# A change to a kernel

A Trainium2 kernel in Tile for eight cores. Each change is traced through the code before it is run; then its result is given, and at the end why.

## The inputs

From the reference program:

~~~python
D_MODEL = 1024
BATCH = 1
SEQ = 1024
DEPTH = 1
GRID_W = 64
CTX_LEN = 256
EPS = 1e-6
RG_WIDTH = D_MODEL
RG_BLOCKS = 16
RG_BLOCK = RG_WIDTH // RG_BLOCKS
RG_C = 8.0
CONV_W = 4
CONV_PAD_LEFT = 2
ML_WIDTH = D_MODEL
ML_HEADS = 4
ML_HEAD_DIM = ML_WIDTH // ML_HEADS
ML_QKV_BLOCK = 4
ML_CHUNK = 64
N_IN = 2 * RG_WIDTH + 2 * ML_WIDTH + 2 * D_MODEL
D_FF = int(math.ceil(8 * D_MODEL / 3 / 256)) * 256
kernel_name = "hybrid_rglru_mlstm_dit_block"
~~~

## The kernel

This version passes the check below. Parts that the changes do not touch are left out, as marked.

~~~python
from contextlib import ExitStack
import ml_dtypes
import numpy as np
import concourse.bass as bass
import concourse.tile as tile
from concourse import mybir
BF = mybir.dt.bfloat16
F32 = mybir.dt.float32
FR = mybir.dt.float32r
AF = mybir.ActivationFunctionType
ALU = mybir.AluOpType
AX = mybir.AxisListType
# ... lines 13 to 17 left out
NEG = -1.0e30
NJ = 11
D_FF = 2816
def input_shard_spec():
# ... lines 22 to 31 left out
        "ml_norm_g": (None, ALL),
        "ml_skip": (None, ALL),
# ... lines 34 to 41 stand in the diff
        f32[d, :, 0:128] = ok
        f32[d, 127 if d == 0 else 0, 128:256] = 1.0
        p = np.array([0, 1] + [2 + n for n in range(8)]) if d == 0 else np.array([1, 0] + [9 - n for n in range(8)])
        before = p[:, None] < p[None, :]
# ... lines 46 to 53 stand in the diff
    sb[:, 128:256] = 1.0
    sb[:, 256:288] = (i[:, None] // 4) == np.arange(32)[None, :]
    return f32.reshape(256, -1), b16.reshape(256, -1).astype(bf), idf, sb.astype(bf)
def kernel(tc, ins, outs):
    nc = tc.nc
    V, S, P, T, Y = nc.vector, nc.scalar, nc.gpsimd, nc.tensor, nc.sync
    pid = nc.partition_id()
    d = pid % 2
    par = (pid // 2) * 2 + (1 - d)
# ... lines 63 to 68 left out
    with es:
        ps = es.enter_context(tc.psum_pool(name="ps", bufs=8))
        K = es.enter_context(tc.sbuf_pool(name="keep", bufs=1))
        es.enter_context(tc.manual_schedule(engines={ET.PE, ET.Activation, ET.DVE, ET.Pool}))
        A = es.enter_context(tc.sbuf_pool(name="arena", bufs=1))
        def bank(dt=F32, shape=None):
            return ps.tile(shape or [128, 512], dt, name="bank", tag="bank")
        def at(kb, shape, dt, name, bufs=None):
            return A.tile(shape, dt, name=name, offset=int(kb * 1024), bufs=bufs)
        def exchange(dst, src, stream, **pat):
            with tc.collective(replica_groups=GROUP, shared_outs=[dst], sems=1, stream=stream) as cc:
                (r,) = cc.sems
                inc = cc.remote_dma_broadcast_einops(dst, src, remote_sem=r, **pat)
                cc.wait_inc(r, inc, acquire=[dst])
        hp = pid // 2
        cst = K.tile([128, 288], BF, name="cst")
        S.dma_start(out=cst[:], in_=t_cs[:, :])
        identb, onesb, bmask = cst[:, 0:128], cst[:, 128:256], cst[:, 256:288]
# ... lines 87 to 92 left out
        rgw = at(41, [128, 2, 2, 128], BF, "rgw")
        V.memset(rgw[:], 0.0)
        epsf = K.tile([128, 1], F32, name="epsf")
        V.memset(epsf[:], EPS)
        ss = K.tile([128, 3], F32, name="ss")
        V.memset(ss[:], 1.0)
        onesf = K.tile([128, 128], F32, name="onesf")
        V.memset(onesf[:], 1.0)
        S.dma_start(out=va[0:8, :], in_=ins["c"][0].rearrange("(k p) -> k p", p=128))
# ... lines 102 to 108 stand in the diff
        wmv = ins["w_mod"][0].rearrange("(k p) n -> p k n", p=128)
        Y.dma_start(out=wmA[:], in_=wmv[:, :, bass.ds(pid * 256, 256)])
        Y.dma_start(out=va[16:18, :], in_=ins["b_mod"][0, bass.ds(pid * 256, 256)].rearrange("(k p) -> k p", p=128))
        Y.dma_start(out=va[18:26, :], in_=ins["norm1_g"][0].rearrange("(k p) -> k p", p=128))
        xa = at(0, [128, 10, 1024], BF, "xa")
        win = ins["w_in"][0].rearrange("(k p) n -> p k n", p=128)
        w1 = at(28, [128, 8, 256], BF, "w1")
        identf = K.tile([128, 128], F32, name="identf")
        for s in range(10):
            if s == 2:
                Y.dma_start(out=identf[:], in_=t_ci[:, :])
            if s == 4:
                Y.dma_start(out=w1[:], in_=win[:, :, bass.ds(hp * 256 + 2048, 256)])
            Y.dma_start(out=xa[:, s, :], in_=xv[8 * s : 8 * s + 8, :, :] if s < 8 else ins["ctx"][0, 128 * (s - 8) : 128 * (s - 7), :])
        w1r = at(156.25, [128, 8, 128], BF, "w1r")
        Y.dma_start(out=w1r[:], in_=win[:, :, bass.ds(pid * 128, 128)])
        Y.dma_start(out=vb[19:21, :], in_=ins["rg_lambda"][0])
        for b in range(2):
            Y.dma_start(out=vb[4 + 4 * b : 8 + 4 * b, :], in_=ins["ml_conv_w"][0, :, bass.ds(hp * 256 + b * 128, 128)])
        Y.dma_start(out=vb[13:15, :], in_=ins["ml_conv_b"][0, bass.ds(hp * 256, 256)].rearrange("(b n) -> b n", b=2))
# ... lines 129 to 135 left out
        for q, nm in enumerate(("ml_wq", "ml_wk", "ml_wv")):
            Y.dma_start(out=w4[:, q], in_=ins[nm][0, bass.ds(hp * 64, 64)].rearrange("(b n) i o -> (n i) b o", b=2))
        wgt = K.tile([128, 2, 2, 3, 2, 4], BF, name="wgt")
        for g, nm in enumerate(("ml_wi", "ml_wf")):
            for q in range(2):
                for b in range(2):
                    Y.dma_start(
                        out=wgt[:, g, q, :, b],
                        in_=ins[nm][0, q].rearrange("(q r) h -> r q h", q=3)[bass.ds(hp * 256 + 128 * b, 128)],
                    )
        for g, nm in enumerate(("rg_wa", "rg_wx")):
            for b in range(2):
                Y.dma_start(
                    out=rgw[b * 64 : b * 64 + 64, :, g, b * 64 : b * 64 + 64],
                    in_=ins[nm][0, :, b].rearrange("d i o -> i d o"),
                )
# ... lines 152 to 160 stand in the diff
        Y.dma_start(out=va2[12:20, :], in_=ins["final_norm_g"][:].rearrange("(k p) -> k p", p=128))
        ub = at(136, [128, 2, 1288], FR, "ub")
        rb = at(188.5, [128, 1288], BF, "rb")
        z8 = K.tile([128, 8], F32, name="z8")
        P.memset(z8[:], 0.0)
        for t in (ub[:, 0], ub[:, 1], rb[:]):
            P.tensor_copy(t[:, 0:2], z8[:, 0:2])
            P.tensor_copy(t[:, 1026:1029], z8[:, 0:3])
            P.tensor_copy(t[:, 1285:1288], z8[:, 0:3])
        pv = bank(BF, [128, 128])
        T.transpose(pv[:], va[:], identb)
        junk = at(173.25, [128, 1024], BF, "junk")
        V.scalar_tensor_tensor(junk[:], x_t[:], 1.0, x_t[:], op0=ALU.mult, op1=ALU.mult, accum_out=ss[:, 0:1])
# ... lines 174 to 176 left out
        S.activation(sil[:].rearrange("p k c -> p c k"), vA[:, 0:16].rearrange("p (c k) -> p c k", c=2), AF.Silu)
        mmine = K.tile([128, 5], F32, name="mmine")
        rs = mmine[:, 4:5]
        S.activation(rs, ss[:, 0:1], AF.Sqrt, scale=1.0 / 1024, bias=epsf[:])
# ... lines 181 to 192 left out
        gat32 = at(48, [128, 8, 1280], FR, "gat32")
        gat = at(88, [128, 8, 1280], BF, "gat")
        def xtile(s):
            pt = bank(BF, [128, 8, 128])
            for k in range(8):
                T.transpose(pt[:, k, :], xa[:, s, k * 128 : k * 128 + 128], identb)
            (V.tensor_copy if s % 2 else S.copy)(gat32[:, :, 128 * s : 128 * s + 128], pt[:])
# ... lines 200 to 203 left out
        P.dma_start(out=wmB[:], in_=wmv[:, :, bass.ds(pid * 512 + 2048, 512)])
        w2 = at(108, [128, 8, 4, 128], BF, "w2")
# ... lines 206 to 212 left out
        g1n, g2n, gfn = vA[:, 18:26], vA[:, 36:44], vA[:, 44:52]
        s1 = K.tile([128, 8, 2], F32, name="s1")
        for c in range(2):
            V.scalar_tensor_tensor(s1[:, :, c], mv[:, 8:16, c], 1.0, g1n, op0=ALU.add, op1=ALU.mult)
        shb = K.tile([128, 8, 2], BF, name="shb")
        wl = at(116, [128, 8, 384], FR, "wl")
        wc = at(128, [128, 8, 256], FR, "wc")
        wcr = at(169.25, [128, 8, 128], FR, "wcr")
# ... lines 221 to 226 left out
        rsb = at(183.5, [128, 1280], F32, "rsb")
# ... lines 228 to 232 left out
        pb = bank()
# ... lines 234 to 236 left out
        bias = K.tile([128, 3, 2], F32, name="bias")
        V.tensor_copy(bias[:, 0:2], pb[:, 0:4].rearrange("p (j c) -> p j c", c=2))
        def gat_scale(eng, k):
            eng.tensor_tensor(gat[:, k, :], gat32[:, k, :], rsb[:], op=ALU.mult)
        def evac(o, hh):
            n = 256 if hh == 2 else 512
            t = at(191.25, [128, 512], F32, "ev", bufs=2)
            V.tensor_tensor(t[:, 0:n], o[:, 0:n], rsb[:, 512 * hh : 512 * hh + n], op=ALU.mult)
            return t[:, 0:n]
        def proj(b, hh):
            n = 256 if hh == 2 else 512
            o = bank()
            for k in range(8):
                w = wl[:, k, b * 128 : b * 128 + 128] if hh < 2 else wc[:, k, b * 128 : b * 128 + 128] if b < 2 else wcr[:, k, :]
                T.matmul(o[:, 0:n], w, gat32[:, k, 512 * hh : 512 * hh + n], start=(k == 0), stop=(k == 7))
            t = evac(o, hh)
            bi = bias[:, b, (1 if hh == 2 else 0) : (2 if hh == 2 else 1)]
            if hh == 2:
                dst = ub[:, b, 1029:1285] if b < 2 else rb[:, 1029:1285]
                S.activation(dst, t, AF.Identity, bias=bi)
            elif b < 2:
                S.activation(ub[:, b, 2 + 512 * hh : 2 + 512 * hh + 512], t, AF.Identity, bias=bi)
            else:
                dst = rb[:, 2:1026].rearrange("p (r c) -> p c r", c=64)[:, 32 * hh : 32 * hh + 32, :]
                S.activation(dst, t.rearrange("p (c r) -> p c r", r=16), AF.Identity, bias=bi)
        proj(0, 0)
        for s in range(6, 8):
# ... lines 264 to 324 stand in the diff
                        None,
# ... lines 326 to 355 stand in the diff
            if len(sent) > 1:
                tc.add_manual_dep(
# ... lines 358 to 360 left out
        def mat(kb, nm, name):
            t = at(kb, [128, 8, 1024], BF, name)
            for h in range(4):
# ... lines 364 to 370 stand in the diff
            for g in range(2):
                bulk(t[:, :, g, :], fsrc[:, :, g * D_FF + 256 * j : g * D_FF + 256 * j + 256])
            wfi[j] = t
        gofs = [8, 16, 24, 32, 40, 112]
        wfo = {}
        def ffn_out(j):
            n = 4 if j < 5 else 2
            t = at(gofs[j], [128, n, 1024], BF, f"wfo{j}")
            for a in range(0, n, 2):
                r0 = 512 * j + 128 * a
# ... lines 381 to 387 stand in the diff
            for j in range(4):
                T.matmul(o[:, 0:n], cdr[:, j, :] if i == 0 else cdm[:, i - 1, j, :], buf[:, base + j : base + j + n], start=(j == 0), stop=(j == 3))
# ... lines 390 to 413 stand in the diff
        gpm = K.tile([128, 8, 10, 2], F32, name="gpm")
# ... lines 415 to 430 stand in the diff
                T.matmul(pb2[:, 2 * b : 2 * b + 2], w2[:, k, b, :], shb[:, k, :], start=(k == 0), stop=(k == 7))
# ... lines 432 to 436 left out
        thr = [big[:, 0, :], big[:, 2, :]]
        thi = [big[:, 1, :], big[:, 3, :]]
# ... lines 439 to 450 stand in the diff
        xs = at(130.5, [128, 1024], BF, "xs")
        P.tensor_scalar(xs[:], xcb[:].rearrange("p b t -> p (b t)")[:, bass.ds(d * 1280 + 256, 1024)], ngh[:, 1:2], None, op0=ALU.mult)
        kw = at(178.4375, [128, 10, 256], BF, "kw")
        def do_qt(b, hh):
            o = bank()
            T.matmul(o[:], mqk[:, b, :], xc[:, b, 256 + 512 * hh : 768 + 512 * hh], start=True, stop=True)
            V.tensor_copy(qt[:, b, 512 * hh : 512 * hh + 512], o[:])
        def do_vx(cc):
# ... lines 459 to 467 stand in the diff
                c = 2 * cc + c2
# ... lines 469 to 495 stand in the diff
        fx = K.tile([128, 10], F32, name="fx")
# ... lines 497 to 504 stand in the diff
        S.activation(dum[:], epsf[:], AF.Exp)
        li = K.tile([128, 10], F32, name="li")
# ... lines 507 to 518 stand in the diff
        totb = K.tile([10, 128], F32, name="totb")
        V.tensor_copy(totb[:], o[0:10, 0:128])
        do_vx(0)
        o2 = bank()
        T.matmul(o2[:, 0:10], tri, lf[:], start=True, stop=False)
        T.matmul(o2[:, 0:10], totb[:], bef, start=False, stop=True)
        xrb = at(132.5, [128, 1280], BF, "xrb")
        for seg in (2, 0, 1):
            o, n = conv(rb[:], 0, seg)
            p0 = segpos[seg]
            S.activation(xrb[:, p0 : p0 + n], o[:, 0:n], AF.Identity, bias=rgcb)
        Bc = K.tile([128, 10], F32, name="Bc")
# ... lines 531 to 557 stand in the diff
        V.tensor_scalar(Mp[:], Mp[:], 0.0, None, op0=ALU.max)
        Mi = K.tile([128, 10], F32, name="Mi")
        V.tensor_tensor(Mi[:], Mp[:], Mend[:], op=ALU.max)
        Mt = K.tile([128, 10], F32, name="Mt")
        V.tensor_tensor(Mt[:], Mp[:], Ml[:], op=ALU.max)
        nMt = K.tile([128, 10], F32, name="nMt")
        V.tensor_scalar(nMt[:], Mt[:], -1.0, None, op0=ALU.mult)
        D = K.tile([128, 4, 10], F32, name="D")
        V.tensor_tensor(D[:, 1], Gc[:], Mi[:], op=ALU.subtract)
        V.tensor_tensor(D[:, 0], Mp[:], Mt[:], op=ALU.subtract)
# ... lines 568 to 587 stand in the diff
            for n in range(4):
                c = 2 + 4 * hh + n
                S.activation(W[:, 4 * hh + n, :], o[:, n * 128 : (n + 1) * 128], AF.Exp, bias=Gc[:, c : c + 1])
            sc = bank()
            for n in range(4):
                c = 4 * hh + n
                for b in range(2):
                    T.matmul(
                        sc[:, n * 128 : (n + 1) * 128],
                        xc[:, b, 256 + c * 128 : 256 + (c + 1) * 128],
                        qt[:, b, c * 128 : (c + 1) * 128],
# ... lines 599 to 637 stand in the diff
            Cp, Cn = Cs[(i + 1) % 2], Cs[i % 2]
            if i < 9:
                for b in range(2):
                    o = bank()
                    T.matmul(o[:, 0:257], kwf[:, bass.ds(n * 256 + b * 128, 128)], vxf[:, bass.ds(n * 257, 257)], start=True, stop=True)
                    if i == 0:
                        V.tensor_copy(Cn[:, b, :], o[:, 0:257])
                    else:
                        V.scalar_tensor_tensor(Cn[:, b, :], Cp[:, b, :], D[:, 3, bass.ds(n, 1)], o[:, 0:257], op0=ALU.mult, op1=ALU.add)
            if i >= 2:
                m = n - 2
                oi = bank()
                T.matmul(oi[:, 0:257], PTf[:, bass.ds(m * 128, 128)], vxf[:, bass.ds(n * 257, 257)], start=True, stop=False)
                for b in range(2):
                    T.matmul(oi[:, 0:257], qtb[:, b, bass.ds(m * 128, 128)], Cp[:, b, :], start=False, stop=(b == 1))
                dn = K.tile([128, 1], F32, name="dn", bufs=2)
                V.scalar_tensor_tensor(dn[:], oi[:, 256:257], -1.0, D[:, 2, bass.ds(n, 1)], op0=ALU.mult, op1=ALU.max)
                V.tensor_tensor(dn[:], dn[:], oi[:, 256:257], op=ALU.max)
                V.reciprocal(dn[:], dn[:])
# ... lines 657 to 684 stand in the diff
        V.scalar_tensor_tensor(s2[:], mvB[:, 16:24, 0], 1.0, g2n, op0=ALU.add, op1=ALU.mult)
# ... lines 686 to 696 stand in the diff
        ag = at(177.0, [128, 4, 2], F32, "ag")
# ... lines 698 to 702 left out
        S.activation(hr[:], ag[:, :, 1], AF.Sqrt, bias=epsf[:])
# ... lines 704 to 708 left out
        for h in range(2):
            o = bank(BF, [128, 4, 128])
            for m in range(4):
                mm = 4 * h + m
                T.transpose(o[:, m, :], hn[:, mm // 2, (mm % 2) * 128 : (mm % 2) * 128 + 128], identb)
            V.tensor_tensor(yml[:, 4 * h : 4 * h + 4, :], o[:], bal[:, 4 * h : 4 * h + 4, 0, :], op=ALU.mult)
            V.tensor_tensor(yml[:, 4 * h : 4 * h + 4, :], yml[:, 4 * h : 4 * h + 4, :], bal[:, 4 * h : 4 * h + 4, 1, :], op=ALU.add)
        mix = at(136.0, [128, 8, 128], BF, "mix")
        mrg = at(138.0, [128, 8, 128], F32, "mrg")
        for h in range(2):
            o = bank()
# ... lines 720 to 727 stand in the diff
            o = bank()
            for m in range(4):
                mm = 4 * h + m
# ... lines 731 to 737 stand in the diff
        x1 = at(154.25, [128, 8, 128], F32, "x1")
        sqb = at(158.25, [128, 8, 128], BF, "sqb")
        osum = bank()
        for mm in range(9):
            if mm < 8:
                h, m = divmod(mm, 4)
                if m == 0:
                    o = bank()
                for k in range(8):
                    T.matmul(o[:, m * 128 : (m + 1) * 128], wo[:, k, mm * 128 : (mm + 1) * 128], mix[:, k, :], start=(k == 0), stop=(k == 7))
                V.scalar_tensor_tensor(x1[:, mm, :], o[:, m * 128 : (m + 1) * 128], gate1h[:, mm : mm + 1], xT[:, mm, :], op0=ALU.mult, op1=ALU.add)
                S.activation(sqb[:, mm, :], x1[:, mm, :], AF.Square)
            if mm > 0:
                T.matmul(osum[:, 0:128], onesb, sqb[:, mm - 1, :], start=(mm == 1), stop=(mm == 8))
        ffn_out(3)
        ffn_out(4)
        r2 = at(176.25, [128, 128], F32, "r2")
        S.activation(r2[:], osum[:, 0:128], AF.Sqrt, scale=1.0 / 1024, bias=epsf[:])
        V.reciprocal(r2[:], r2[:])
        hT = at(160.25, [128, 8, 128], BF, "hT")
        for m in range(8):
            z = at(172.75, [128, 128], F32, "z", bufs=3)
            V.scalar_tensor_tensor(z[:], x1[:, m, :], s2[:, m : m + 1], r2[:], op0=ALU.mult, op1=ALU.mult)
            S.activation(hT[:, m, :], z[:], AF.Identity, bias=sh2[:, m : m + 1])
        S.activation(dum[:], epsf[:], AF.Silu)
        act = at(162.25, [128, 2 * NJ, 128], BF, "act")
        for j in range(NJ):
# ... lines 765 to 771 left out
            S.activation(sg[:], o[:, 0:256], AF.Silu)
            V.tensor_tensor(act[:, 2 * j : 2 * j + 2, :].rearrange("p a t -> p (a t)"), sg[:], o[:, 256:512], op=ALU.mult)
        for j in range(6):
            if j not in wfo:
                ffn_out(j)
        S.activation(dum[:], epsf[:], AF.Sqrt)
        x2 = at(168.75, [128, 8, 128], F32, "x2")
# ... lines 779 to 797 stand in the diff
        fin = at(174.25, [128, 1024], BF, "fin")
        V.tensor_scalar(fin[:, 0:512], oT[0][:].rearrange("p a t -> p (a t)"), r3[:], None, op0=ALU.mult)
        S.activation(fin[:, 512:1024], oT[1][:].rearrange("p a t -> p (a t)"), AF.Copy, scale=r3[:])
        oall = at(48, [128, 8, 1024], BF, "oall")
        exchange(oall[:], fin[:], "out", repeat="R p f -> S p R f")
# ... lines 803 to 805 left out
~~~

## The check

Each version is built for the chip and then run in the instruction-level simulator with its race detector on. The run must end, and the outputs must be finite and agree with the reference within bounds. A version can fail by a data race, a semaphore race, a deadlock, NaN or inf, wrong values, a read of memory that it has not written, or a refusal by the build. The simulator fills memory that was never written with NaN and refuses most reads of bytes that still belong to an earlier tile. Tile gives a tile its slot at its first write; tiles of one tag take their slots in the order in which the code first writes them, while other ready work may be reordered; a deadlock over slots is found when the kernel is built. The race detector takes semaphore waits and drains, with what follows from them, as order. Queue order serves between TensorE's matmuls and transposes, except in the row-tile case below; on another engine it does not order a compute instruction's write after an earlier compute instruction's read, whatever the distance. It also counts as data races, when nothing orders them, two engines on one PSUM bank and 32-partition quadrant, reads included; two matmuls from different row tiles of one tiling mode into one bank and quadrant; and two Pool instructions in which different Q7 cores both read or both write the same 16 partitions, the cores being counted from each operand's start partition. A wait on an engine's compute instruction covers its earlier compute instructions. Most reads of SBUF or PSUM bytes last written under another tensor's name are refused, padding included.

## Change 1, to the kernel above

~~~diff
--- before.py
+++ after.py
@@ -34,8 +34,8 @@
     }
 def _consts():
     bf = ml_dtypes.bfloat16
-    f32 = np.zeros((2, 128, 128 + 128 + 100 + 10), np.float32)
-    b16 = np.zeros((2, 128, 1024), np.float32)
+    f32 = np.zeros((2, 128, 128 + 128 + 100 + 10 + 2), np.float32)
+    b16 = np.zeros((2, 128, 512), np.float32)
     i = np.arange(128)
     for d in range(2):
         ok = (i[:, None] <= i[None, :]) if d == 0 else (i[:, None] >= i[None, :])
@@ -46,8 +46,8 @@
         f32[d, :, 256:356] = np.where(before.T, 0.0, NEG).reshape(1, 100)
         f32[d, :10, 356:366] = before
         mst = np.where(ok, 0.0, NEG)
-        b16[d, :, 0:512] = np.tile(mst.T, (1, 4))
-        b16[d, :, 512:1024] = np.tile(mst, (1, 4))
+        f32[d, :, 366 + (1 - d)] = NEG
+        b16[d, :, :] = np.tile(mst, (1, 4))
     idf = np.eye(128, dtype=np.float32)
     sb = np.zeros((128, 128 + 128 + 32), np.float32)
     sb[:, 0:128] = np.eye(128)
@@ -102,7 +102,7 @@
         S.dma_start(out=va[8:16, :], in_=ins["c_ctx"][:].rearrange("(k p) -> k p", p=128))
         dum = K.tile([128, 1], F32, name="dum")
         S.activation(dum[:], epsf[:], AF.Silu)
-        x_t = K.tile([128, 1024], BF, name="x_t")
+        x_t = at(175.25, [128, 1024], BF, "x_t")
         xv = ins["x"][0].rearrange("(r c) e -> c r e", c=64)
         Y.dma_start(out=x_t[:], in_=xv[bass.ds(pid * 8, 8), :, :])
         wmA = at(24, [128, 8, 256], BF, "wmA")
@@ -152,9 +152,9 @@
         gbias = K.tile([128, 2], BF, name="gbias")
         Y.dma_start(out=gbias[:, 0:1], in_=ins["ml_bi"][0, 0, :].partition_broadcast(128))
         Y.dma_start(out=gbias[:, 1:2], in_=ins["ml_bf"][0, 0, :].partition_broadcast(128))
-        dcf = at(44, [128, 366], F32, "dcf")
+        dcf = at(44, [128, 368], F32, "dcf")
         Y.dma_start(out=dcf[:], in_=t_cf[bass.ds(d * 128, 128), :])
-        dcb = at(46, [128, 1024], BF, "dcb")
+        dcb = at(46, [128, 512], BF, "dcb")
         Y.dma_start(out=dcb[:], in_=t_cb[bass.ds(d * 128, 128), :])
         Y.dma_start(out=va2[0:4, :], in_=ins["b_mod"][0, bass.ds(pid * 512 + 2048, 512)].rearrange("(k p) -> k p", p=128))
         Y.dma_start(out=va2[4:12, :], in_=ins["norm2_g"][0].rearrange("(k p) -> k p", p=128))
@@ -264,61 +264,34 @@
             xtile(s)
         proj(1, 0)
         for s in range(8, 10):
-            S.activation(junk[:], xa[:, s, :], AF.Square, accum_out=ss[:, s - 7 : s - 6])
+            xtile(s)
+        for k in range(8):
+            S.activation(wc[:, k], w1[:, k], AF.Copy, scale=s1[:, k, 1:2])
+        for s in range(8, 10):
+            V.scalar_tensor_tensor(junk[:], xa[:, s, :], 1.0, xa[:, s, :], op0=ALU.mult, op1=ALU.mult, accum_out=ss[:, s - 7 : s - 6])
         rsc = K.tile([128, 2], F32, name="rsc")
         S.activation(rsc[:], ss[:, 1:3], AF.Sqrt, scale=1.0 / 1024, bias=epsf[:])
         V.reciprocal(rsc[:], rsc[:])
-        for s in range(8, 10):
-            xtile(s)
-        o = bank()
-        for r_ in range(2):
-            T.matmul(o[:, r_ * 128 : (r_ + 1) * 128], rsc[:, r_ : r_ + 1].to_broadcast([128, 128]), identf[:], start=True, stop=True)
-        S.copy(rsb[:, 1024:1280], o[:, 0:256])
-        for k in range(8):
-            S.activation(wc[:, k], w1[:, k], AF.Copy, scale=s1[:, k, 1:2])
-        S.activation(dum[:], epsf[:], AF.Silu)
-        for k in range(5):
-            gat_scale(P, k)
         pvb = bank(BF, [128, 128])
         T.transpose(pvb[:], vb[:], identb)
         vB = K.tile([128, 128], F32, name="vB")
         V.tensor_copy(vB[:], pvb[:])
         rgcb, mlcb = vB[:, 12:13], vB[:, 13:15]
-        proj(0, 1)
-        cdr = at(36, [128, 4, 128], BF, "cdr")
-        cdm = at(32, [128, 2, 4, 128], FR, "cdm")
-        for b in range(2):
-            for j in range(4):
-                V.tensor_scalar(cdm[:, b, j, :], identb, vB[:, 4 + 4 * b + j : 5 + 4 * b + j], None, op0=ALU.mult)
-        proj(1, 1)
         bdn = at(37, [128, 3, 2, 32, 4], BF, "bdn")
         for q in range(3):
             for b in range(2):
-                V.tensor_tensor(
+                P.tensor_tensor(
                     bdn[:, q, b],
                     w4[:, q, b, :].unsqueeze(1).to_broadcast([128, 32, 4]),
                     bmask.unsqueeze(2).to_broadcast([128, 32, 4]),
                     op=ALU.mult,
                 )
         bd = [[bdn[:, q, b].rearrange("p n o -> p (n o)") for b in range(2)] for q in range(3)]
-        proj(0, 2)
-        pb = bank()
-        for k in range(8):
-            T.matmul(pb[:, 0:2], w1r[:, k, :], shb[:, k, :], start=(k == 0), stop=(k == 7))
-        V.tensor_copy(bias[:, 2], pb[:, 0:2])
-        for k in range(8):
-            V.tensor_scalar(wl[:, k, 256:384], w1r[:, k], s1[:, k, 0:1], None, op0=ALU.mult)
-        pbt = bank(BF, [128, 6, 128])
-        for q in range(3):
-            for b in range(2):
-                T.transpose(pbt[:, 2 * q + b, :], bd[q][b], identb)
-        bdt = at(38.5, [128, 6, 128], BF, "bdt")
-        V.tensor_copy(bdt[:], pbt[:])
         wgo = K.tile([128, 3, 2, 4, 2, 2], BF, name="wgo")
         for g in range(2):
             for b in range(2):
                 for q in range(3):
-                    V.tensor_scalar(
+                    P.tensor_scalar(
                         wgo[:, q, b, :, :, g],
                         wgt[:, g, :, q, b].rearrange("p d h -> p h d"),
                         1.0 / 32 if q == 1 else 0.5,
@@ -326,30 +299,53 @@
                         op0=ALU.mult,
                     )
         wgf = wgo[:].rearrange("p q b h d g -> p q b (h d g)")
+        cdr = at(36, [128, 4, 128], BF, "cdr")
+        for j in range(4):
+            P.tensor_scalar(cdr[:, j, :], identb, vB[:, j : j + 1], None, op0=ALU.mult)
+        xT = K.tile([128, 8, 128], BF, name="xT")
+        P.tensor_copy(xT[:], gat32[:, :, bass.ds(pid * 128, 128)])
+        for k in range(6):
+            gat_scale(P, k)
+        proj(0, 1)
+        cdm = at(32, [128, 2, 4, 128], FR, "cdm")
+        for b in range(2):
+            for j in range(4):
+                V.tensor_scalar(cdm[:, b, j, :], identb, vB[:, 4 + 4 * b + j : 5 + 4 * b + j], None, op0=ALU.mult)
+        o = bank()
+        for r_ in range(2):
+            T.matmul(o[:, r_ * 128 : (r_ + 1) * 128], rsc[:, r_ : r_ + 1].to_broadcast([128, 128]), identf[:], start=True, stop=True)
+        S.copy(rsb[:, 1024:1280], o[:, 0:256])
+        S.activation(dum[:], epsf[:], AF.Silu)
+        proj(0, 2)
+        pbt = bank(BF, [128, 6, 128])
+        for q in range(3):
+            for b in range(2):
+                T.transpose(pbt[:, 2 * q + b, :], bd[q][b], identb)
+        bdt = at(38.5, [128, 6, 128], BF, "bdt")
+        V.tensor_copy(bdt[:], pbt[:])
+        proj(1, 1)
+        pb = bank()
+        for k in range(8):
+            T.matmul(pb[:, 0:2], w1r[:, k, :], shb[:, k, :], start=(k == 0), stop=(k == 7))
+        V.tensor_copy(bias[:, 2], pb[:, 0:2])
+        for k in range(8):
+            V.tensor_scalar(wl[:, k, 256:384], w1r[:, k], s1[:, k, 0:1], None, op0=ALU.mult)
         proj(1, 2)
         pg = bank()
         for b in range(2):
             T.matmul(pg[:, 32 * b : 32 * b + 16], bdt[:, b, :], wgf[:, 0, b, :], start=True, stop=False)
             T.matmul(pg[:, 32 * b : 32 * b + 16], bdt[:, 2 + b, :], wgf[:, 1, b, :], start=False, stop=True)
             T.matmul(pg[:, 32 * b + 16 : 32 * b + 32], bdt[:, 4 + b, :], wgf[:, 2, b, :], start=True, stop=True)
-        gxu = K.tile([128, 64], FR, name="gxu")
+        gxu = K.tile([128, 64], BF, name="gxu")
         V.tensor_copy(gxu[:], pg[:, 0:64])
         pqk = bank()
         for b in range(2):
             T.matmul(pqk[:, b * 128 : (b + 1) * 128], bdt[:, b, :], bdt[:, 2 + b, :], start=True, stop=True)
         mqk = at(40, [128, 2, 128], FR, "mqk")
         V.tensor_scalar(mqk[:], pqk[:, 0:256].rearrange("p (b n) -> p b n", b=2), 1.0 / 16, None, op0=ALU.mult)
-        bdv = at(43, [128, 2, 128], FR, "bdv")
-        for b in range(2):
-            V.tensor_copy(bdv[:, b, :], bd[2][b])
-        for j in range(4):
-            V.tensor_scalar(cdr[:, j, :], identb, vB[:, j : j + 1], None, op0=ALU.mult)
-        gbf = K.tile([128, 2], F32, name="gbf")
-        V.tensor_copy(gbf[:], gbias[:])
-        hb = K.tile([128, 4], F32, name="hb")
-        V.tensor_scalar(hb[:], vB[:, 15:19], 0.5, None, op0=ALU.mult)
-        ngh = K.tile([128, 2], F32, name="ngh")
-        V.tensor_scalar(ngh[:], vB[:, 21:23], 0.5, None, op0=ALU.mult)
+        ubb = at(26, [128, 2, 1288], BF, "ubb")
+        V.tensor_copy(ubb[:, 0], ub[:, 0])
+        V.tensor_copy(ubb[:, 1], ub[:, 1])
         sent = []
         def bulk(out, in_):
             t = Y.dma_start(out=out, in_=in_)
@@ -364,7 +360,7 @@
                 bulk(t[:, 2 * h : 2 * h + 2], ins[nm][0].rearrange("(k p) n -> p k n", p=128)[:, 2 * h : 2 * h + 2])
             return t
         fsrc = ins["w_ffn_in"][0].rearrange("(k p) n -> p k n", p=128)
-        fofs = [88, 96, 104, 48, 56, 64, 72, 80, 120, 128, 0]
+        fofs = [48, 56, 64, 72, 80, 88, 96, 104, 120, 128, 0]
         wfi = {}
         def ffn_in(j):
             t = at(fofs[j], [128, 8, 2, 256], BF, f"wfi{j}")
@@ -381,7 +377,6 @@
                 bulk(t[:, a : a + 2, :], ins["w_ffn_out"][0, r0 : r0 + 256, :].rearrange("(a p) n -> p a n", p=128))
             wfo[j] = t
         wbr = mat(0, "w_branch_rg", "wbr")
-        wbm = mat(16, "w_branch_ml", "wbm")
         def conv(buf, i, seg):
             o = bank()
             base, n = (1027, 256) if seg == 2 else (512 * seg, 512)
@@ -390,24 +385,29 @@
             return o, n
         segpos = {0: 256, 1: 768, 2: 0}
         xc = at(146.25, [128, 2, 1280], FR, "xc")
+        xcb = at(156.25, [128, 2, 1280], BF, "xcb")
         def mlconv(b):
             for seg in (2, 0, 1):
                 o, n = conv(ub[:, b], 1 + b, seg)
                 p0 = segpos[seg]
                 S.activation(xc[:, b, p0 : p0 + n], o[:, 0:n], AF.Silu, bias=mlcb[:, b : b + 1])
+        def upos(c):
+            return 1029 + 128 * c if c < 2 else 2 + 128 * (c - 2)
         def gate_half(part):
             pgt = bank()
             for c in range(10):
-                u0 = 1029 + 128 * c if c < 2 else 2 + 128 * (c - 2)
                 for b in range(2):
-                    src = xc[:, b, c * 128 : (c + 1) * 128] if part == 0 else ub[:, b, u0 : u0 + 128]
+                    src = xcb[:, b, c * 128 : (c + 1) * 128] if part == 0 else ubb[:, b, upos(c) : upos(c) + 128]
                     T.matmul(pgt[:, c * 16 : c * 16 + 16], src, gxu[:, 32 * b + 16 * part : 32 * b + 16 * part + 16], start=(b == 0), stop=(b == 1))
             return pgt[:, 0:160].rearrange("p (c s g) -> p s c g", s=8, g=2)
         mlconv(0)
         mlconv(1)
-        for k in range(8):
-            S.activation(wcr[:, k], w1r[:, k], AF.Copy, scale=s1[:, k, 1:2])
-        gat_scale(V, 6)
+        for b in range(2):
+            for p0, n in ((0, 256), (256, 512), (768, 512)):
+                V.tensor_copy(xcb[:, b, p0 : p0 + n], xc[:, b, p0 : p0 + n])
+                if b == 0 and p0 == 768:
+                    for k in range(8):
+                        V.tensor_scalar(wcr[:, k], w1r[:, k], s1[:, k, 1:2], None, op0=ALU.mult)
         gpu = K.tile([128, 8, 10, 2], F32, name="gpu")
         V.tensor_copy(gpu[:], gate_half(1))
         proj(2, 0)
@@ -415,16 +415,22 @@
         V.tensor_tensor(gpm[:], gate_half(0), gpu[:], op=ALU.add)
         gpa = K.tile([128, 8, 20], F32, name="gpa")
         exchange(gpa[:], gpm[:].rearrange("p s c g -> p s (c g)"), "gates", rearrange="R p S f -> S p R f")
-        xcb = at(156.25, [128, 2, 1280], BF, "xcb")
-        for b in range(2):
-            P.tensor_copy(xcb[:, b, :], xc[:, b, :])
-        gat_scale(P, 5)
+        hb = K.tile([128, 4], F32, name="hb")
+        V.tensor_scalar(hb[:], vB[:, 15:19], 0.5, None, op0=ALU.mult)
+        ngh = K.tile([128, 2], F32, name="ngh")
+        V.tensor_scalar(ngh[:], vB[:, 21:23], 0.5, None, op0=ALU.mult)
+        gbf = K.tile([128, 2], F32, name="gbf")
+        V.tensor_copy(gbf[:], gbias[:])
+        S.activation(dum[:], epsf[:], AF.Exp)
+        kap = K.tile([128, 2], F32, name="kap")
+        S.activation(kap[:], vB[:, 19:21], AF.Exp, scale=-1.0)
         pvl = bank(BF, [128, 128])
         T.transpose(pvl[:], va2[:], identb)
         V.tensor_copy(vA[:, 32:52], pvl[:, 0:20])
         mmB = K.tile([128, 8], F32, name="mmB")
         mods(wmB, 4, mmB[:], 32)
-        w2s = w2
+        mallB = K.tile([128, 8, 8], F32, name="mallB")
+        exchange(mallB[:], mmB[:], "modsB", repeat="R p f -> S p R f")
         pb2 = bank()
         for b in range(4):
             for k in range(8):
@@ -439,12 +445,6 @@
         ta = [big[:, 4, :], big[:, 5, :]]
         aa = [big[:, 6, :], big[:, 7, :]]
         hdd = ta
-        def rg_tanh(dd):
-            for g in range(2):
-                for p0, n in ((0, 256), (256, 512), (768, 512)):
-                    o = bank()
-                    T.matmul(o[:, 0:n], rgw[:, dd, g, :], xrb[:, p0 : p0 + n], start=True, stop=True)
-                    S.activation((thr, thi)[g][dd][:, p0 : p0 + n], o[:, 0:n], AF.Tanh, scale=0.5, bias=hb[:, 2 * g + dd : 2 * g + dd + 1])
         qt = at(161.25, [128, 2, 1024], FR, "qt")
         vx = at(173.25, [128, 10, 257], BF, "vx")
         P.memset(vx[:, :, 256:257], 1.0)
@@ -459,9 +459,8 @@
             o = bank()
             for c2 in range(2):
                 c = 2 * cc + c2
-                u0 = 1029 + 128 * c if c < 2 else 2 + 128 * (c - 2)
                 for b in range(2):
-                    T.matmul(o[:, c2 * 256 + b * 128 : c2 * 256 + b * 128 + 128], ub[:, b, u0 : u0 + 128], bdv[:, b, :], start=True, stop=True)
+                    T.matmul(o[:, c2 * 256 + b * 128 : c2 * 256 + b * 128 + 128], ubb[:, b, upos(c) : upos(c) + 128], bd[2][b], start=True, stop=True)
             V.tensor_copy(vx[:, 2 * cc : 2 * cc + 2, 0:256], o[:].rearrange("p (c n) -> p c n", c=2))
             o = bank(BF, [128, 2, 2, 128])
             for c2 in range(2):
@@ -469,27 +468,50 @@
                 for b in range(2):
                     T.transpose(o[:, c2, b, :], xcb[:, b, c * 128 : (c + 1) * 128], identb)
             V.tensor_copy(kw[:, 2 * cc : 2 * cc + 2, :], o[:].rearrange("p c b n -> p c (b n)"))
+        def rg_tanh(dd):
+            for g in range(2):
+                for p0, n in ((0, 256), (256, 512), (768, 512)):
+                    o = bank()
+                    T.matmul(o[:, 0:n], rgw[:, dd, g, :], xrb[:, p0 : p0 + n], start=True, stop=True)
+                    S.activation((thr, thi)[g][dd][:, p0 : p0 + n], o[:, 0:n], AF.Tanh, scale=0.5, bias=hb[:, 2 * g + dd : 2 * g + dd + 1])
+            V.scalar_tensor_tensor(thi[dd], thi[dd], 1.0, xrb[:], op0=ALU.add, op1=ALU.mult)
+        def rg1(dd):
+            S.activation(ta[dd], thr[dd], AF.Tanh, scale=kap[:, dd : dd + 1], bias=kap[:, dd : dd + 1])
+            S.activation(aa[dd], thr[dd], AF.Exp, scale=nkap[:, dd : dd + 1], bias=nkap[:, dd : dd + 1])
+            S.activation(thr[dd], thr[dd], AF.Exp, scale=nkap2[:, dd : dd + 1], bias=nkap2[:, dd : dd + 1])
+            V.scalar_tensor_tensor(thr[dd], thr[dd], 1.0, ta[dd], op0=ALU.add, op1=ALU.mult)
+        def rg2(dd):
+            S.activation(ta[dd], thr[dd], AF.Sqrt, scale=0.25)
+            P.tensor_tensor(thi[dd], thi[dd], ta[dd], op=ALU.mult)
+        def rg3(dd):
+            hd, a_, b_ = hdd[dd], aa[dd], thi[dd]
+            if dd == 0:
+                V.tensor_tensor_scan(hd, a_, b_, 0.0, op0=ALU.mult, op1=ALU.add)
+            else:
+                V.tensor_tensor_scan(hd[:, 255::-1], a_[:, 255::-1], b_[:, 255::-1], 0.0, op0=ALU.mult, op1=ALU.add)
+                V.tensor_tensor_scan(hd[:, 1279:255:-1], a_[:, 1279:255:-1], b_[:, 1279:255:-1], hd[:, 0:1], op0=ALU.mult, op1=ALU.add)
         for b in range(2):
             for hh in range(2):
                 do_qt(b, hh)
-        proj(2, 1)
-        bun = at(136, [128, 8, 5, 128], BF, "bun")
-        SLOT = (4, 0, 2, 3)
+        bun = at(136, [128, 8, 3, 128], BF, "bun")
+        bun2 = at(142, [128, 8, 2, 128], BF, "bun2")
+        DST = ((bun, 2), (bun, 0), (bun2, 0), (bun2, 1))
+        w2s = w2
         def lat_proj(b, hh):
             o = bank()
             for k in range(8):
                 T.matmul(o[:], w2s[:, k, b, :], gat[:, k, 512 * hh : 512 * hh + 512], start=(k == 0), stop=(k == 7))
+            t, q = DST[b]
             S.activation(
-                bun[:, 4 * hh : 4 * hh + 4, SLOT[b], :],
+                t[:, 4 * hh : 4 * hh + 4, q, :],
                 o[:].rearrange("p (s t) -> p s t", s=4),
                 AF.Tanh if b else AF.Gelu_apprx_tanh,
                 scale=0.5 if b else 1.0,
                 bias=halfb[:, b : b + 1] if b else bias2[:, 0:1],
             )
-        tri, eend = dcf[:, 0:128], dcf[:, 128:256]
+        tri = dcf[:, 0:128]
         pbm = dcf[:, 256:356].rearrange("p (a b) -> p a b", a=10)
         bef = dcf[0:10, 356:366]
-        S.activation(dum[:], epsf[:], AF.Exp)
         gs = K.tile([128, 20], F32, name="gs")
         V.tensor_reduce(gs[:], gpa[:].rearrange("p r f -> p f r"), axis=AX.X, op=ALU.add)
         gv = gs[:].rearrange("p (c g) -> p c g", g=2)
@@ -497,8 +519,6 @@
         V.tensor_scalar(fx[:], gv[:, :, 1], gbf[:, 1:2], None, op0=ALU.add)
         sp = K.tile([128, 10], F32, name="sp")
         V.scalar_tensor_tensor(sp[:], fx[:], -1.0, fx[:], op0=ALU.mult, op1=ALU.max)
-        kap = K.tile([128, 2], F32, name="kap")
-        S.activation(kap[:], vB[:, 19:21], AF.Exp, scale=-1.0)
         S.activation(sp[:], sp[:], AF.Exp, scale=-1.0)
         S.activation(sp[:], sp[:], AF.Ln, bias=1.0)
         S.activation(kap[:], kap[:], AF.Ln, bias=1.0)
@@ -507,12 +527,14 @@
         V.tensor_scalar(li[:], gv[:, :, 0], gbf[:, 0:1], None, op0=ALU.add)
         for k in range(8):
             V.tensor_scalar(w2s[:, k], w2[:, k], s1[:, k, 0:1], None, op0=ALU.mult)
-        gat_scale(V, 7)
+        proj(2, 1)
         proj(2, 2)
         lf = K.tile([128, 10], F32, name="lf")
         V.scalar_tensor_tensor(lf[:], fx[:], 0.0, sp[:], op0=ALU.min, op1=ALU.subtract)
         nkap = K.tile([128, 2], F32, name="nkap")
         V.tensor_scalar(nkap[:], kap[:], -4.0, None, op0=ALU.mult)
+        nkap2 = K.tile([128, 2], F32, name="nkap2")
+        V.tensor_scalar(nkap2[:], kap[:], -8.0, None, op0=ALU.mult)
         V.tensor_scalar(kap[:], kap[:], 4.0, None, op0=ALU.mult)
         o = bank()
         T.matmul(o[0:10, 0:128], lf[:], onesf[:], start=True, stop=True)
@@ -531,27 +553,27 @@
         V.tensor_copy(Bc[:], o2[:, 0:10])
         Gc = K.tile([128, 10], F32, name="Gc")
         V.tensor_tensor(Gc[:], li[:], Bc[:], op=ALU.subtract)
+        o = bank()
+        T.transpose(o[0:10, 0:128], Gc[:], identf[:])
         do_vx(1)
-        rg_tanh(0)
+        Gr = at(191.25, [10, 3, 128], F32, "Gr")
+        zr = at(192.75, [10, 128], F32, "zr")
+        P.memset(zr[:], 0.0)
+        V.tensor_copy(Gr[:, 0, :], o[0:10, 0:128])
+        gmx = K.tile([10, 1], F32, name="gmx")
+        V.tensor_reduce(gmx[:], Gr[:, 0, :], axis=AX.X, op=ALU.max)
+        V.tensor_tensor_scan(Gr[:, 1, :], zr[:], Gr[:, 0, :], NEG, op0=ALU.add, op1=ALU.max)
+        V.tensor_tensor_scan(Gr[:, 2, ::-1], zr[:], Gr[:, 0, ::-1], NEG, op0=ALU.add, op1=ALU.max)
+        V.tensor_scalar(Gr[:, 1, :], Gr[:, 1, :], dcf[0:10, 366:367], None, op0=ALU.add)
+        V.scalar_tensor_tensor(Gr[:, 1, :], Gr[:, 2, :], dcf[0:10, 367:368], Gr[:, 1, :], op0=ALU.add, op1=ALU.max)
+        om = bank()
+        T.matmul(om[:, 16:26], gmx[:].to_broadcast([10, 128]), identf[0:10, 0:10], start=True, stop=True)
+        T.transpose(om[:, 0:10], Gr[:, 1, :], identf[0:10, 0:10])
         Ml = K.tile([128, 10], F32, name="Ml")
-        for g0, g1 in ((0, 4), (4, 8), (8, 10)):
-            n = g1 - g0
-            o = bank()
-            T.matmul(o[:, 0 : n * 128], identb, dcb[:, 0 : n * 128], start=True, stop=False)
-            for c in range(g0, g1):
-                T.matmul(
-                    o[:, (c - g0) * 128 : (c - g0 + 1) * 128], Gc[:, c : c + 1].to_broadcast([128, 128]), identf[:], start=False, stop=(c == g1 - 1)
-                )
-            V.tensor_reduce(Ml[:, g0:g1], o[:, 0 : n * 128].rearrange("p (c s) -> p c s", s=128), axis=AX.X, op=ALU.max)
-        do_vx(2)
-        rg_tanh(1)
-        o = bank()
-        T.matmul(o[:, 0:10], eend, Ml[:], start=True, stop=True)
-        do_vx(3)
-        do_vx(4)
         Mend = K.tile([128, 10], F32, name="Mend")
-        V.tensor_copy(Mend[:], o[:, 0:10])
-        mx = K.tile([128, 10, 10], F32, name="mx")
+        V.tensor_copy(Mend[:], om[:, 16:26])
+        V.tensor_copy(Ml[:], om[:, 0:10])
+        mx = at(193.25, [128, 10, 10], F32, "mx")
         V.tensor_tensor(mx[:], pbm, Mend[:].unsqueeze(1).to_broadcast([128, 10, 10]), op=ALU.add)
         Mp = K.tile([128, 10], F32, name="Mp")
         V.tensor_reduce(Mp[:], mx[:], axis=AX.X, op=ALU.max)
@@ -568,20 +590,15 @@
         V.tensor_tensor(D[:, 2], nMt[:], Bc[:], op=ALU.subtract)
         V.tensor_tensor(D[:, 3], Mp[:], Mi[:], op=ALU.subtract)
         S.activation(D[:], D[:], AF.Exp)
-        def rg1(dd):
-            S.activation(ta[dd], thr[dd], AF.Tanh, scale=kap[:, dd : dd + 1], bias=kap[:, dd : dd + 1])
-            S.activation(aa[dd], thr[dd], AF.Exp, scale=nkap[:, dd : dd + 1], bias=nkap[:, dd : dd + 1])
-            P.tensor_tensor(thr[dd], aa[dd], aa[dd], op=ALU.mult)
-        rg1(0)
-        lat_proj(1, 0)
-        for c in (0, 1, 2, 9, 3, 8, 4, 7, 5, 6):
-            V.tensor_scalar(kw[:, c, :], kw[:, c, :], D[:, 1, c : c + 1], None, op0=ALU.mult)
+        rg_tanh(0)
+        for cc in (2, 3, 4):
+            do_vx(cc)
         qtb = at(169.25, [128, 2, 1024], BF, "qtb")
         W = at(124, [128, 8, 128], BF, "W")
         PT = W
-        for hh in range(2):
-            o = bank()
-            T.matmul(o[:], identb, dcb[:, 512:1024], start=True, stop=False)
+        def weights_half(hh):
+            o = bank()
+            T.matmul(o[:], identb, dcb[:], start=True, stop=False)
             for n in range(4):
                 c = 2 + 4 * hh + n
                 T.matmul(o[:, n * 128 : (n + 1) * 128], nMt[:, c : c + 1].to_broadcast([128, 128]), identf[:], start=False, stop=(n == 3))
@@ -599,39 +616,34 @@
                         start=(b == 0),
                         stop=(b == 1),
                     )
-            V.tensor_tensor(PT[:, 4 * hh : 4 * hh + 4, :].rearrange("p n t -> p (n t)"), sc[:], W[:, 4 * hh : 4 * hh + 4, :].rearrange("p n t -> p (n t)"), op=ALU.mult)
             o = bank()
             for n in range(4):
                 T.matmul(o[:, n * 128 : (n + 1) * 128], D[:, 0, 2 + 4 * hh + n : 3 + 4 * hh + n].to_broadcast([128, 128]), identf[:], start=True, stop=True)
             for b in range(2):
                 V.tensor_tensor(qtb[:, b, 512 * hh : 512 * hh + 512], qt[:, b, 512 * hh : 512 * hh + 512], o[:], op=ALU.mult)
+            V.tensor_tensor(PT[:, 4 * hh : 4 * hh + 4, :].rearrange("p n t -> p (n t)"), sc[:], W[:, 4 * hh : 4 * hh + 4, :].rearrange("p n t -> p (n t)"), op=ALU.mult)
+        for c in (0, 1, 2, 9, 3, 8, 4, 7, 5, 6):
+            V.tensor_scalar(kw[:, c, :], kw[:, c, :], D[:, 1, c : c + 1], None, op0=ALU.mult)
+        weights_half(0)
+        rg_tanh(1)
+        weights_half(1)
+        rg1(0)
         rg1(1)
-        lat_proj(1, 1)
-        for dd in range(2):
-            V.scalar_tensor_tensor(thi[dd], thi[dd], 1.0, xrb[:], op0=ALU.add, op1=ALU.mult)
+        for k in (6, 7):
+            gat_scale(V, k)
+        lat_proj(1, 0)
         hO = at(120, [128, 8 * 256], BF, "hO")
         Cs = [at(126 + 1.0625 * i, [128, 2, 257], BF, f"C{i}") for i in range(2)]
         kwf = kw[:].rearrange("p c n -> p (c n)")
         vxf = vx[:].rearrange("p c n -> p (c n)")
         PTf = PT[:].rearrange("p c n -> p (c n)")
-        def rg2(dd):
-            V.scalar_tensor_tensor(thr[dd], thr[dd], 1.0, ta[dd], op0=ALU.add, op1=ALU.mult)
-            S.activation(ta[dd], thr[dd], AF.Sqrt, scale=0.25)
-            P.tensor_tensor(thi[dd], thi[dd], ta[dd], op=ALU.mult)
-        def rg3(dd):
-            hd, a_, b_ = hdd[dd], aa[dd], thi[dd]
-            if dd == 0:
-                V.tensor_tensor_scan(hd, a_, b_, 0.0, op0=ALU.mult, op1=ALU.add)
-            else:
-                V.tensor_tensor_scan(hd[:, 255::-1], a_[:, 255::-1], b_[:, 255::-1], 0.0, op0=ALU.mult, op1=ALU.add)
-                V.tensor_tensor_scan(hd[:, 1279:255:-1], a_[:, 1279:255:-1], b_[:, 1279:255:-1], hd[:, 0:1], op0=ALU.mult, op1=ALU.add)
         extra = {
-            0: lambda: (lat_proj(2, 0), rg2(0)),
-            1: lambda: lat_proj(2, 1),
-            2: lambda: (lat_proj(3, 0), rg2(1)),
-            3: lambda: lat_proj(3, 1),
-            5: lambda: (lat_proj(0, 0), rg3(0)),
-            7: lambda: (lat_proj(0, 1), rg3(1)),
+            1: lambda: lat_proj(1, 1),
+            2: lambda: rg2(0),
+            3: lambda: lat_proj(0, 0),
+            5: lambda: (lat_proj(0, 1), rg3(0)),
+            6: lambda: rg2(1),
+            8: lambda: rg3(1),
         }
         for i in range(10):
             n = i + d * (1 - 2 * i) if i < 2 else i + d * (11 - 2 * i)
@@ -657,28 +669,31 @@
                 S.activation(hO[:, bass.ds(m * 256, 256)], oi[:, 0:256], AF.Copy, scale=dn[:])
             if i in extra:
                 extra[i]()
-        for j in range(3):
-            ffn_in(j)
-        ffn_out(5)
+        wbm = mat(16, "w_branch_ml", "wbm")
         wo = mat(32, "w_out", "wo")
-        mallB = K.tile([128, 8, 8], F32, name="mallB")
-        exchange(mallB[:], mmB[:], "modsB", repeat="R p f -> S p R f")
-        H = at(116, [128, 8, 256], BF, "H")
-        exchange(H[:], hO[:].rearrange("p (s f) -> p s f", s=8), "h", rearrange="R p S f -> S p R f")
-        V.tensor_tensor(hdd[0][:, 256:1280], hdd[0][:, 256:1280], hdd[1][:, 256:1280], op=ALU.add)
-        V.tensor_tensor(
-            bun[:, :, 4, :].rearrange("p s (c r) -> p s c r", r=16),
-            hdd[0][:, 256:1280].rearrange("p (r s c) -> p s c r", s=8, c=8),
-            bun[:, :, 4, :].rearrange("p s (c r) -> p s c r", r=16),
-            op=ALU.mult,
-        )
         V.scalar_tensor_tensor(
             bun[:, :, 1, :], bun[:, :, 0, :], 1.0, xs[:].rearrange("p (s t) -> p s t", s=8), op0=ALU.add, op1=ALU.mult
         )
         V.tensor_scalar(bun[:, :, 0, :], bun[:, :, 0, :], 1.0, ngh[:, 0:1], op0=ALU.add, op1=ALU.mult)
-        bal = at(183.5, [128, 8, 5, 128], BF, "bal")
+        V.tensor_tensor(hdd[0][:, 256:1280], hdd[0][:, 256:1280], hdd[1][:, 256:1280], op=ALU.add)
+        V.tensor_tensor(
+            bun[:, :, 2, :].rearrange("p s (c r) -> p s c r", r=16),
+            hdd[0][:, 256:1280].rearrange("p (r s c) -> p s c r", s=8, c=8),
+            bun[:, :, 2, :].rearrange("p s (c r) -> p s c r", r=16),
+            op=ALU.mult,
+        )
+        H = at(116, [128, 8, 256], BF, "H")
+        exchange(H[:], hO[:].rearrange("p (s f) -> p s f", s=8), "h", rearrange="R p S f -> S p R f")
+        bal = at(183.5, [128, 8, 3, 128], BF, "bal")
         exchange(bal[:].rearrange("p r a t -> p r (a t)"), bun[:].rearrange("p s a t -> p s (a t)"), "bundle", rearrange="R p S f -> S p R f")
-        for j in range(3, 10):
+        for g in range(2):
+            for hh in range(2):
+                lat_proj(2 + g, hh)
+        bal2 = at(189.5, [128, 8, 2, 128], BF, "bal2")
+        exchange(bal2[:].rearrange("p r a t -> p r (a t)"), bun2[:].rearrange("p s a t -> p s (a t)"), "bundle2", rearrange="R p S f -> S p R f")
+        for j in range(8):
+            ffn_in(j)
+        for j in range(8, 10):
             ffn_in(j)
         mvB = mallB[:].rearrange("p r (i c) -> p (r i) c", c=2)
         s2 = K.tile([128, 8], F32, name="s2")
@@ -686,11 +701,6 @@
         gate1h = K.tile([128, 8], F32, name="gate1h")
         V.tensor_scalar(gate1h[:], mvB[:, 0:8, 0], 0.5, None, op0=ALU.mult)
         sh2, gate2 = mvB[:, 8:16, 0], mvB[:, 24:32, 0]
-        px = bank(BF, [128, 8, 128])
-        xT = at(181.5, [128, 8, 128], BF, "xT")
-        for k in range(8):
-            T.transpose(px[:, k, :], x_t[:, k * 128 : (k + 1) * 128], identb)
-        V.tensor_copy(xT[:], px[:])
         hsum = at(146.25, [128, 4, 2, 128], F32, "hsum")
         V.tensor_tensor(hsum[:].rearrange("p h a n -> p h (a n)"), H[:, 0::2, :], H[:, 1::2, :], op=ALU.add)
         st = at(176.75, [128, 4, 6], F32, "st")
@@ -720,8 +730,8 @@
             for m in range(4):
                 mm = 4 * h + m
                 for k in range(8):
-                    T.matmul(o[:, m * 128 : (m + 1) * 128], wbr[:, k, mm * 128 : (mm + 1) * 128], bal[:, k, 4, :], start=(k == 0), stop=(k == 7))
-            V.scalar_tensor_tensor(mrg[:, 4 * h : 4 * h + 4, :], bal[:, 4 * h : 4 * h + 4, 2, :], 1.0, o[:].rearrange("p (m t) -> p m t", m=4), op0=ALU.add, op1=ALU.mult)
+                    T.matmul(o[:, m * 128 : (m + 1) * 128], wbr[:, k, mm * 128 : (mm + 1) * 128], bal[:, k, 2, :], start=(k == 0), stop=(k == 7))
+            V.scalar_tensor_tensor(mrg[:, 4 * h : 4 * h + 4, :], bal2[:, 4 * h : 4 * h + 4, 0, :], 1.0, o[:].rearrange("p (m t) -> p m t", m=4), op0=ALU.add, op1=ALU.mult)
         ffn_in(10)
         ffn_out(0)
         for h in range(2):
@@ -731,7 +741,7 @@
                 for k in range(8):
                     T.matmul(o[:, m * 128 : (m + 1) * 128], wbm[:, k, mm * 128 : (mm + 1) * 128], yml[:, k, :], start=(k == 0), stop=(k == 7))
             mml = at(142.0, [128, 4, 128], F32, "mml", bufs=2)
-            V.scalar_tensor_tensor(mml[:], bal[:, 4 * h : 4 * h + 4, 3, :], 1.0, o[:].rearrange("p (m t) -> p m t", m=4), op0=ALU.add, op1=ALU.mult)
+            V.scalar_tensor_tensor(mml[:], bal2[:, 4 * h : 4 * h + 4, 1, :], 1.0, o[:].rearrange("p (m t) -> p m t", m=4), op0=ALU.add, op1=ALU.mult)
             V.tensor_tensor(mix[:, 4 * h : 4 * h + 4, :], mml[:], mrg[:, 4 * h : 4 * h + 4, :], op=ALU.add)
         ffn_out(1)
         ffn_out(2)
@@ -779,19 +789,22 @@
         osum2 = bank()
         oT = [bank(F32, [128, 4, 128]) for _ in range(2)]
         xg = at(64, [128, 8, 128], F32, "xg")
-        for mm in range(9):
-            if mm < 8:
+        o2 = [bank(), bank()]
+        for j in range(6):
+            for mm in range(8):
                 h, m = divmod(mm, 4)
-                if m == 0:
-                    o = bank()
-                for j in range(2 * NJ):
-                    T.matmul(o[:, m * 128 : (m + 1) * 128], wfo[j // 4][:, j % 4, mm * 128 : (mm + 1) * 128], act[:, j, :], start=(j == 0), stop=(j == 2 * NJ - 1))
-                V.scalar_tensor_tensor(x2[:, mm, :], o[:, m * 128 : (m + 1) * 128], gate2[:, mm : mm + 1], x1[:, mm, :], op0=ALU.mult, op1=ALU.add)
-                S.activation(sqb[:, mm, :], x2[:, mm, :], AF.Square)
-                V.tensor_scalar(xg[:, mm, :], x2[:, mm, :], gfn[:, mm : mm + 1], None, op0=ALU.mult)
-            if mm > 0:
-                T.matmul(osum2[:, 0:1], sqb[:, mm - 1, :], onesb[:, 0:1], start=(mm == 1), stop=(mm == 8))
-                T.transpose(oT[(mm - 1) // 4][:, (mm - 1) % 4, :], xg[:, mm - 1, :], identf[:])
+                for a in range(4 if j < 5 else 2):
+                    jj = 4 * j + a
+                    T.matmul(
+                        o2[h][:, m * 128 : (m + 1) * 128], wfo[j][:, a, mm * 128 : (mm + 1) * 128], act[:, jj, :], start=(jj == 0 and m == 0), stop=(jj == 2 * NJ - 1)
+                    )
+                if j == 5:
+                    V.scalar_tensor_tensor(x2[:, mm, :], o2[h][:, m * 128 : (m + 1) * 128], gate2[:, mm : mm + 1], x1[:, mm, :], op0=ALU.mult, op1=ALU.add)
+                    S.activation(sqb[:, mm, :], x2[:, mm, :], AF.Square)
+                    V.tensor_scalar(xg[:, mm, :], x2[:, mm, :], gfn[:, mm : mm + 1], None, op0=ALU.mult)
+        for mm in range(8):
+            T.matmul(osum2[:, 0:1], sqb[:, mm, :], onesb[:, 0:1], start=(mm == 0), stop=(mm == 7))
+            T.transpose(oT[mm // 4][:, mm % 4, :], xg[:, mm, :], identf[:])
         r3 = at(177.5, [128, 1], F32, "r3")
         S.activation(r3[:], osum2[:, 0:1], AF.Sqrt, scale=1.0 / 1024, bias=epsf[:])
         V.reciprocal(r3[:], r3[:])
~~~

### Trace

1. Hunks in order.
- `_consts`: f32 gains two columns holding NEG at 366 + (1 - d); b16 is halved to the one mask.
- `x_t` moves to arena 175.25; `dcf` is 368 wide and `dcb` 512.
- The projection section is reordered. `bdn`, `wgo`, `cdr`, `xT` and six `gat_scale` calls go to Pool, and the write of `rsb[:, 1024:1280]` moves below them.
- `gxu` becomes BF, `ubb` at 26 is new, `bdv` goes.
- `wbm` moves after the recurrence and `fofs` is permuted.
- `xcb` is created earlier and written by DVE; the `wcr` scaling moves to DVE inside that loop.
- `kap`, `hb`, `ngh` and the modsB exchange move earlier.
- `rg_tanh`, `rg1`, `rg2` and `rg3` are regrouped, with `nkap2` new.
- The bundle splits into `bun`/`bal` (3 slots) and `bun2`/`bal2` (2 slots).
- The running maximum is rebuilt with `Gr`, `zr`, `gmx` and scans.
- `weights_half` is a function; `extra` is rearranged.
- The last FFN loop accumulates over j in two banks.

2. Constants. For d = 0, column 367 is NEG and 366 is zero, so the suffix scan `Gr[:, 2]` is suppressed and the prefix scan is kept. For d = 1 the opposite holds. `ok` for d = 0 is row <= column, so the prefix maximum is the required one. `dcf` takes 368 x 4 = 1472 bytes from 44 KiB, ending at 45.4375, below `dcb` at 46, which ends at 47. This closes.

3. `x_t` occupies 175.25 to 177.25 and `junk` ends at 175.25. `vx` (173.25, 5140 bytes, to about 178.27) later covers `x_t`. The old late transposes of `x_t` are gone, and `xT` comes from `gat32`. The printed square of `x_t` stands far above the first write of `vx`. Closed.

4. Early `gat_scale`. Is all of `rsb` written before Pool reads it? The call is `eng.tensor_tensor(gat[:, k, :], gat32[:, k, :], rsb[:], op=ALU.mult)`, over all 1280 columns. For k = 0, 3 and 5 the read stands before `S.copy(rsb[:, 1024:1280], o[:, 0:256])`; formerly it stood after. Columns 1024 to 1279 have no earlier printed writer. The lines after the creation of `rsb` (228 to 232) are left out, so a fill there is not excluded. `lat_proj` reads only columns 0 to 1023 of `gat`, so bad values there would not reach an output, but the read itself is a serious suspicion. It stays open on the unseen lines.

5. `ubb` takes 2 x 1288 x 2 = 5152 bytes from 26 to about 31.03, over `wmA` (24 to 28) and `w1` (28 to 32). The printed `wc` reads of `w1` come before it. All six `proj(0, .)` and `proj(1, .)` calls, and the Pool padding writes, precede the copies, so every `ub` column is written. `wbm` at 16 to 32 now comes after `do_vx(4)`, the last reader of `ubb`. Closed.

6. `xcb` and `wcr`. Bytes first: `xc` is 2 x 1280 x 4 = 10240 bytes from 146.25, ending at 156.25. `xcb` is 5120 bytes, 156.25 to 161.25. `w1r = at(156.25, [128, 8, 128], BF, "w1r")` is 2048 bytes, 156.25 to 158.25. The two overlap in full over `w1r`. Who reads `w1r` last?

7. The loop by hand. With b = 0, trip p0 = 0 is `V.tensor_copy(xcb[:, b, p0 : p0 + n], xc[:, b, p0 : p0 + n])`, the first write of `xcb`. Trip p0 = 256 writes again, and so does p0 = 768. Only then comes `V.tensor_scalar(wcr[:, k], w1r[:, k], s1[:, k, 1:2], None, op0=ALU.mult)` for k = 0 to 7, reading `w1r`. Trips with b = 1 follow.
The first write of `xcb` needs the range freed by `w1r`, and that release depends on every accessor of `w1r`, these eight reads included. All are DVE instructions, and DVE stands in `tc.manual_schedule(engines={ET.PE, ET.Activation, ET.DVE, ET.Pool})`, so the written order is kept. The copy waits for reads placed behind it on its own engine: a cycle. Before the change, ScalarE read `w1r` above the creation of `xcb`.

8. Could the earlier `at` call for `xcb` change this? The slot is given at first write, still above the reads. Were the copy to proceed regardless, columns 0 to 1023 of `xcb[:, 0]` would cover all 2048 bytes of `w1r`, and the later reads would meet another tile's bytes. No schedule in written order satisfies both.

9. Stabilizer. `Gc` [128, 10] transposes to `o[0:10, 0:128]`. `om[:, 16:26]` is a K = 10 product of broadcast `gmx` and an identity, and the transpose then writes `om[:, 0:10]`. The start flag clears bits and leaves data, as the Trainium skill's PSUM page states, so columns 16 to 25 survive. `Gr`, `zr` and `mx` lie from 191.25 to about 193.64, over `ev`, whose last use is in `proj(2, 2)` above. Closed.

10. Final FFN. `start=(jj == 0 and m == 0)` clears each bank once. m = 1, 2 and 3 then find clear bits and overwrite, and later jj add, by the same PSUM rule. `osum2`, two `oT` and two `o2` make five of eight banks. The start flags and the bank count are closed.

11. Bundles. `bun` covers 136 to 142 and `bun2` 142 to 146, over a finished `ub`. `bal` covers 183.5 to 189.5 and `bal2` 189.5 to 193.5, over finished `rsb`, `rb` and `Gr`. Closed.

12. Weighing. The `xcb`/`w1r` cycle rests on printed lines alone, holds on every schedule and is met when slots are given at build time. The `rsb` read of step 4 would show only in the run and depends partly on left-out lines. The forecast is that the build finds a deadlock at the first copy into `xcb`; a refused read is the second candidate.

Verdict before the run: it deadlocks (chance of passing: 5 in 100).

### Result

The version deadlocked.

~~~text
concourse.bass_interp.DeadlockException: Deadlock detected!
Tile wbm_1278 (needed by I-1279, InstDMACopy from kernel.py::351) is waiting for a slot of tag 'offset=16384 bytes=16384 bufs=1 align_bytes=32' of pool 'arena' (bufs=1); live tiles on the bytes of that tag's free slots: ubb_576.
Tile xcb_585 (needed by I-622, InstTensorCopy from kernel.py::407) is waiting for a slot of tag 'offset=160000 bytes=5120 bufs=1 align_bytes=32' of pool 'arena' (bufs=1); live tiles on the bytes of that tag's free slots: w1r_153.
If tiles on the same bytes must be live at the same time, give one of them other bytes, for example with offset= or a larger ring window.
Core 0, ins I-623, InstTensorCopy from kernel.py::407 deadlocked waiting for instruction I-622, InstTensorCopy from kernel.py::407 to start in instruction I-623
Core 0, ins I-624, InstTensorCopy from kernel.py::407 deadlocked waiting for instruction I-623, InstTensorCopy from kernel.py::407 to start in instruction I-624
Core 0, ins I-625, InstTensorScalarPtr from kernel.py::410 deadlocked waiting for instruction I-624, InstTensorCopy from kernel.py::407 to start in instruction I-625
Core 0, ins I-626, InstTensorScalarPtr from kernel.py::410 deadlocked waiting for instruction I-625, InstTensorScalarPtr from kernel.py::410 to start in instruction I-626
Core 0, ins I-627, InstTensorScalarPtr from kernel.py::410 deadlocked waiting for instruction I-626, InstTensorScalarPtr from kernel.py::410 to start in instruction I-627
Core 0, ins I-632, InstTensorScalarPtr from kernels/tile_ow
~~~

## Why change 1 failed

Another version passed the same check. Against the failing version (the hunks that bear on the fault; 5 others are left out):

~~~diff
--- before.py
+++ after.py
@@ -346,6 +346,8 @@
         ubb = at(26, [128, 2, 1288], BF, "ubb")
         V.tensor_copy(ubb[:, 0], ub[:, 0])
         V.tensor_copy(ubb[:, 1], ub[:, 1])
+        for k in range(8):
+            V.tensor_scalar(wcr[:, k], w1r[:, k], s1[:, k, 1:2], None, op0=ALU.mult)
         sent = []
         def bulk(out, in_):
             t = Y.dma_start(out=out, in_=in_)
@@ -405,9 +407,6 @@
         for b in range(2):
             for p0, n in ((0, 256), (256, 512), (768, 512)):
                 V.tensor_copy(xcb[:, b, p0 : p0 + n], xc[:, b, p0 : p0 + n])
-                if b == 0 and p0 == 768:
-                    for k in range(8):
-                        V.tensor_scalar(wcr[:, k], w1r[:, k], s1[:, k, 1:2], None, op0=ALU.mult)
         gpu = K.tile([128, 8, 10, 2], F32, name="gpu")
         V.tensor_copy(gpu[:], gate_half(1))
         proj(2, 0)
~~~

The cause is a slot cycle between `xcb` and `w1r`. `xcb` starts at 156.25 KiB, which is the message's `offset=160000`, and takes 5120 bytes. `w1r` has 2048 bytes at the same offset, so it lies wholly inside. The change puts the eight `V.tensor_scalar(wcr[:, k], w1r[:, k], s1[:, k, 1:2], ...)` behind `if b == 0 and p0 == 768`, after three copies into `xcb`. The first copy is I-622, and the message says `xcb_585` waits for a slot while `w1r_153` is live. The reads of `w1r`, from I-625 on, stand behind I-622, I-623 and I-624 on DVE, whose order is the written one under `tc.manual_schedule`. So `w1r` is released only after reads that cannot start. The rule comes from Tile (a slot is given at first write and freed after all accessors) and the message confirms it.

The `wbm_1278` line likely only follows: `ubb` keeps its bytes because its last readers, the matmuls of `do_vx`, stand on TensorE behind those of `gate_half(0)`, which read `xcb` and so wait for the stuck copies.

The repair puts the `wcr` loop after the `ubb` copies and deletes it from the `xcb` loop. `w1r` is then finished before the first write of `xcb`, which cures the cycle rather than silencing it. In the earlier kernel `S.activation(wcr[:, k], w1r[:, k], ...)` stood before `xcb` was written.

On a chip. The build stops while the instructions are being ordered, so no program exists and nothing reaches a chip.

The trace in hindsight. Step 1 is false in two details that do not bear on the verdict. It says that `hb` and `ngh` move earlier, but the diff moves both later, from above `sent = []` to below the gates exchange. It says that six `gat_scale` calls go to Pool, but the earlier kernel already had all six there (`for k in range(5)` and `gat_scale(P, 5)`); they only move. Steps 6 and 7 decided it: 156.25 KiB is 160000 bytes, the sizes are 5120 and 2048, and the order is three copies before eight reads, as I-622 to I-625 show. Step 5's release of `ubb` before `wbm` is right in the written order; the message's `wbm` line is likely downstream of the same stop.

Step 4 rested on left-out lines, and the result leaves it open, not run. The printed hunks of the passing version do not show those lines, so they do not settle it. Step 10's start flags were not run either. Step 12's "refused read" as second candidate was a guess.

To carry over. When a read moves to a later place on an engine with a manual schedule, check that no tile whose bytes overlap the read tile is first written on that engine after the read tile's own first write and before the read. Compare offset and size of both tiles in bytes.
